# A change to a kernel

A Trainium2 kernel in raw Bass. Each change is traced through the code before it is run; then its result is given, and at the end why.

## The inputs

From the reference program:

~~~python
D_MODEL = 1024
BATCH = 1
SEQ = 1024
DEPTH = 2
DEC_BATCH = 8
DEC_SEQ = 16
PAST_LEN = 256
CHUNK = 64
Q_BLOCK = 128
HEAD_DIM = 64
FOX_HEADS = 4
FOX_DIM = FOX_HEADS * HEAD_DIM
FORGET_BIAS_INIT = 3.0
MLA_HEADS = 8
MLA_NOPE = 64
MLA_ROPE = 32
MLA_V = 64
MLA_Q_RANK = 256
MLA_KV_RANK = 128
MLA_DIM = MLA_HEADS * MLA_V
ROPE_THETA = 10000.0
SWA_HEADS = 4
SWA_KV_HEADS = 2
SWA_DIM = SWA_HEADS * HEAD_DIM
WINDOW = 128
WINDOW_CHUNKS = WINDOW // CHUNK
REL_BUCKETS = 32
REL_MAX_DIST = 128
D_MIX = FOX_DIM + MLA_DIM + SWA_DIM
D_FF = 4 * D_MODEL
SPLIT_SIZES = (FOX_DIM, FOX_DIM, FOX_DIM, FOX_HEADS,
               MLA_Q_RANK, MLA_KV_RANK, MLA_ROPE,
               SWA_DIM, SWA_KV_HEADS * HEAD_DIM, SWA_KV_HEADS * HEAD_DIM)
D_IN = sum(SPLIT_SIZES)
NEG_INF = -1e30
EPS = 1e-6
kernel_name = 'hybrid_fox_mla_swa_stream_step'
_drawn_inputs = setup_inputs
def setup_inputs(seed: int = 0) -> dict:
    key = jax.random.key(seed)
    ks = jax.random.split(key, 23)
    nrm = lambda k, shape, scale=1.0: scale * jax.random.normal(k, shape, jnp.float32)
    swa_len = min(WINDOW, PAST_LEN)
    return {
        'x_prompt': nrm(ks[0], (BATCH, SEQ, D_MODEL)),
        'x_sample': nrm(ks[1], (DEC_BATCH, DEC_SEQ, D_MODEL)),
        'cache_fox_k': nrm(ks[2], (DEPTH, DEC_BATCH, PAST_LEN, FOX_HEADS, HEAD_DIM)),
        'cache_fox_v': nrm(ks[3], (DEPTH, DEC_BATCH, PAST_LEN, FOX_HEADS, HEAD_DIM)),
        'cache_fox_logf': jax.nn.log_sigmoid(FORGET_BIAS_INIT + nrm(ks[4], (DEPTH, DEC_BATCH, PAST_LEN, FOX_HEADS))),
        'cache_mla_ckv': nrm(ks[5], (DEPTH, DEC_BATCH, PAST_LEN, MLA_KV_RANK)),
        'cache_mla_krope': nrm(ks[6], (DEPTH, DEC_BATCH, PAST_LEN, MLA_ROPE)),
        'cache_swa_k': nrm(ks[7], (DEPTH, DEC_BATCH, swa_len, SWA_KV_HEADS, HEAD_DIM)),
        'cache_swa_v': nrm(ks[8], (DEPTH, DEC_BATCH, swa_len, SWA_KV_HEADS, HEAD_DIM)),
        'w_in': nrm(ks[9], (DEPTH, D_MODEL, D_IN), D_MODEL ** -0.5),
        'b_forget': FORGET_BIAS_INIT + nrm(ks[10], (DEPTH, FOX_HEADS), 0.5),
        'g_q_a': 1.0 + nrm(ks[11], (DEPTH, MLA_Q_RANK), 0.05),
        'w_uq': nrm(ks[12], (DEPTH, MLA_Q_RANK, MLA_HEADS * (MLA_NOPE + MLA_ROPE)), MLA_Q_RANK ** -0.5),
        'g_kv_a': 1.0 + nrm(ks[13], (DEPTH, MLA_KV_RANK), 0.05),
        'w_ukv': nrm(ks[14], (DEPTH, MLA_KV_RANK, MLA_HEADS * (MLA_NOPE + MLA_V)), MLA_KV_RANK ** -0.5),
        'swa_sinks': nrm(ks[15], (DEPTH, SWA_HEADS), 0.5),
        'w_out': nrm(ks[16], (DEPTH, D_MIX, D_MODEL), D_MIX ** -0.5),
        'g_attn': 1.0 + nrm(ks[17], (DEPTH, D_MODEL), 0.05),
        'g_mlp': 1.0 + nrm(ks[18], (DEPTH, D_MODEL), 0.05),
        'w_up': nrm(ks[19], (DEPTH, D_MODEL, D_FF), D_MODEL ** -0.5),
        'w_down': nrm(ks[20], (DEPTH, D_FF, D_MODEL), D_FF ** -0.5),
        'rel_bias': nrm(ks[21], (REL_BUCKETS, SWA_HEADS), 0.5),
        'g_final': 1.0 + nrm(ks[22], (D_MODEL,), 0.05),
    }
def setup_inputs(seed=0):
    import zlib
    import numpy as np
    out = dict(_drawn_inputs(seed))
    spreads = {}
    factors = {'g_q_a': 8.0, 'swa_sinks': 38.98}
    for name, (base, spread) in spreads.items():
        noise = np.random.default_rng([zlib.crc32(name.encode()), seed]).standard_normal(out[name].shape)
        drawn = base * np.exp(spread * noise) if base else spread * noise
        out[name] = __import__('jax').numpy.asarray(drawn.astype(out[name].dtype))
    for name, factor in factors.items():
        out[name] = (out[name] * factor).astype(out[name].dtype)
    return out
~~~

## The kernel

This version passes the check below. Parts that the changes do not touch are left out, as marked.

~~~python
from contextlib import ExitStack
import concourse.bass as bass
from concourse import mybir
ALU = mybir.AluOpType
ACT = mybir.ActivationFunctionType
AX_X = mybir.AxisListType.X
F32 = mybir.dt.float32
F32R = mybir.dt.float32r
BF16 = mybir.dt.bfloat16
P = 128
D = 1024
DEPTH = 2
NPT = 8
NT = NPT + 1
TOK = NT * P
KC = D // P
STREAMS, NEW = 8, 16
HD = 64
FOX_H, MLA_H, SWA_H = 4, 8, 4
ROPE, QR, KVR = 32, 256, 128
QK_M = HD + ROPE
FF = 4 * D
NEG = -1e30
EPS = 1e-6
SLABS_IN = [(0, 512), (512, 260), (772, 416), (1188, 512)]
D_IN = 1700
FSLAB = 512
NSLAB = FF // FSLAB
# ... lines 29 to 31 left out
PC_OUT = 8
# ... lines 33 to 65 stand in the diff
    def __init__(self, sem, per_layer, before=0):
        self.sem, self.per_layer, self.before = sem, per_layer, before
    def at(self, layer, k):
        return layer * self.per_layer + (k + self.before)
class Chain:
    def __init__(self, eng, steps, layer):
        self.eng, self.steps, self.layer, self.k = eng, steps, layer, 0
    def link(self, ins):
        self.k += 1
        ins.then_inc(self.steps.sem, 1)
        self.eng.wait_ge(self.steps.sem, self.steps.at(self.layer, self.k))
    def close(self):
        assert self.k == self.steps.per_layer, (self.steps.sem, self.k)
def hybrid_step(nc, a, c, o):
    (y_p, y_s, fk_p, fv_p, lf_p, ckv_p, kr_p, sk_p, sv_p, fk_s, fv_s, lf_s, ckv_s, kr_s, sk_s, sv_s) = o
    with ExitStack() as ctx:
        first = 16512
        def at(name, offset, shape, dt=F32):
            return nc.alloc_sbuf_tensor_at(name, shape, dt, offset=first + offset)
        RING = 0
        RAW = RING + NSLOT * 8192
        HT = RAW + 2 * 4096
        Z = HT + 2 * KC * TOK * 4
# ... lines 89 to 96 left out
        def keep(name, shape, dt=F32):
            n = 2 if dt == BF16 else 4
            for s in shape[1:]:
                n *= s
            t = at(name, top[0], shape, dt)
            top[0] += (n + 31) // 32 * 32
            assert top[0] <= END, (top[0], END)
            return t
        identF = keep("identF", [P, P])
        identB = keep("identB", [P, P], BF16)
        cmaskB = keep("cmaskB", [P, P], BF16)
        mmaskB = keep("mmaskB", [P, P], BF16)
# ... lines 109 to 112 left out
        mhalf = keep("mhalf", [P, 2 * NT])
        one = keep("one", [P, 1])
        epsc = keep("epsc", [P, 2 * NT])
# ... lines 116 to 126 stand in the diff
        logf = keep("logf", [P, NT, FOX_H])
        NRM = Z + 41472
        LATT = NRM + 20480
        qkTf = at("qkTf", Z, [P, 4, TOK])
        Vf = at("Vf", Z + 18432, [P, NT, 256])
        qkTs = at("qkTs", Z + 27648, [P, 3, TOK])
# ... lines 133 to 148 left out
        kTm = at("kTm", HT, [QK_M, MLA_H, NPT * P])
        Vm = at("Vm", HT + 32768, [P, NPT, 512])
        nb8 = at("nb8", HT + 49152, [P, FOX_H, NPT * P])
        bias8 = at("bias8", HT + 65536, [P, SWA_H, 256])
        cs = at("cs", HT + 69632, [P, NT, 2, 16])
        kpeTs = at("kpeTs", HT + 70784, [P, P])
        pbuf = [at(f"pbuf{i}", RING + i * 4096, [P, NPT * P]) for i in range(3)]
        lb = [at(f"lb{i}", RING + i * 2048, [P, FOX_H, P]) for i in range(2)]
        krt = at("krt", RING + 8192, [P, 2, NT, 16])
        ptb = [at(f"ptb{i}", RING + 12288 + i * 2048, [P, 512]) for i in range(2)]
# ... lines 159 to 161 left out
        qTm = [at(f"qTm{i}", RING + 24576 + i * 4096, [QK_M, MLA_H, P]) for i in range(2)]
        omix = [at(f"omix{i}", RING + 32768 + i * 4096, [P, D]) for i in range(2)]
# ... lines 164 to 190 left out
        ps = ctx.enter_context(nc.psum_tensor("ps", [P, 8 * 512], F32))
        def bank(i, n=1):
            return ps[:, i * 512:(i + n) * 512]
# ... lines 194 to 204 left out
        xs_d = nc.dram_tensor("residual_scratch", [NT, P, D], F32).ap()
# ... lines 206 to 209 left out
        def signal(name, per_layer, before=0):
            return Signal(ctx.enter_context(nc.semaphore(name)), per_layer, before)
# ... lines 212 to 248 left out
        sc_mm = signal("scores_ready", len(UNITS))
        sm_done = signal("probs_ready", len(UNITS))
        max_done = signal("max_done", NATTN)
# ... lines 252 to 258 stand in the diff
        mix_out = [signal(f"mix_out{i}", 16 * NPT // 2) for i in range(2)]
# ... lines 260 to 270 left out
        sexp = signal("stream_probs_ready", NI)
        snorm = signal("stream_probs_normalised", NI)
        spt = signal("stream_probs_transposed", NI)
        spt_ev = signal("stream_probsT_copied", NI)
        spv = signal("stream_values_product", NI)
        acc_ev = signal("stream_out_copied", 3)
# ... lines 277 to 283 stand in the diff
        m_lo = signal("mixT_lo", NT)
        out_mm = signal("out_product", 18)
# ... lines 286 to 298 stand in the diff
        dve_chain = signal("dve_chain", DVE_CHAIN)
        pool_chain = signal("pool_chain", POOL_CHAIN)
        toks = [slice(t * P, (t + 1) * P) for t in range(NT)]
        def in_piece(l, s, j):
            c0, w = SLABS_IN[s]
# ... lines 304 to 331 left out
        def _(sp):
            def load(dst, src, sem):
                sp.dma_start(dst, src).then_inc(sem.sem, 16)
# ... lines 335 to 353 left out
            with sp.Fori(0, DEPTH) as l:
# ... lines 355 to 388 left out
                sp.wait_ge(z_ev.sem, z_ev.at(l, 36))
# ... lines 390 to 393 left out
                sp.wait_ge(kr_ok.sem, kr_ok.at(l, 1))
                load(kr_p[l, 0].rearrange("(t p) d -> p t d", p=P), zc[:, 0:NPT, 384:416], prep_out)
                load(kr_s[l].rearrange("s q d -> (s q) d"), zc[:, NPT, 384:416], prep_out)
                sp.wait_ge(lat_ok.sem, lat_ok.at(l, NT))
                load(ckv_p[l, 0].rearrange("(t p) d -> p t d", p=P), zc[:, 0:NPT, 256:384], prep_out)
                load(ckv_s[l].rearrange("s q d -> (s q) d"), zc[:, NPT, 256:384], prep_out)
                sp.wait_ge(lf_ok.sem, lf_ok.at(l, 1))
                load(lf_p[l, 0].rearrange("(t p) h -> p t h", p=P), logf[:, 0:NPT, :], prep_out)
                load(lf_s[l].rearrange("s q h -> (s q) h"), logf[:, NPT, :], prep_out)
# ... lines 403 to 409 stand in the diff
                load(kr_c[:].rearrange("p s a d -> p (s a) d"),
# ... lines 411 to 423 left out
                sp.wait_ge(mixs_ok.sem, mixs_ok.at(l, 1))
                sp.wait_ge(prep_out.sem, prep_out.at(l, 16 * 10))
                for i in range(2):
                    sp.wait_ge(mix_out[i].sem, mix_out[i].at(l, 16 * NPT // 2))
                    sp.wait_ge(stg_out[i].sem, stg_out[i].at(l, stg_out[i].per_layer))
                load(mixin[0][:], mix_d[0], mixin_in[0])
                load(mixin[1][:], mix_d[1], mixin_in[1])
# ... lines 431 to 437 stand in the diff
                for t in range(2, NPT):
                    sp.wait_ge(m_tp.sem, m_tp.at(l, t - 1))
# ... lines 440 to 448 left out
                with sp.Fori(0, NSLAB - 1) as s:
# ... lines 450 to 456 stand in the diff
            yp = y_p.rearrange("b (t p) d -> (b t) p d", p=P)
            for t in range(NT):
                sp.wait_ge(fin["yF_done"].sem, t + 1)
                load(yp[t] if t < NPT else y_s.rearrange("s q d -> (s q) d"), h2buf[t % 2][:], fin[f"yF_out{t % 2}"])
            sp.wait_ge(fin["yF_out0"].sem, 16 * 5)
            sp.wait_ge(fin["yF_out1"].sem, 16 * 4)
            sp.wait_ge(prep_out.sem, prep_out.at(DEPTH - 1, 160))
            for i in range(2):
                sp.wait_ge(stg_out[i].sem, stg_out[i].at(DEPTH - 1, stg_out[i].per_layer))
        @block.gpsimd
        def _(pool):
# ... lines 468 to 472 left out
            with pool.Fori(0, DEPTH) as l:
                chain = Chain(pool, pool_chain, l)
# ... lines 475 to 515 left out
        def _(act):
# ... lines 517 to 519 left out
            nc.scalar.copy(mmaskB[:], constB[:]).then_inc(pro.sem, 1)
# ... lines 521 to 524 left out
            with act.Fori(0, DEPTH) as l:
                chain = Chain(act, act_chain, l)
                def hi(i, slot, w, freed, turn=0):
                    for sem, value in freed:
# ... lines 529 to 531 left out
                def square(t, src, scale, junk, out, done):
                    nc.scalar.activation(junk, src, ACT.Square, scale=scale, accum_out=out).then_inc(done.sem, 1)
# ... lines 534 to 540 stand in the diff
                def norm1(t):
# ... lines 542 to 622 left out
                for i in range(len(UNITS) + LAG):
                    if i >= LAG and is_attn(i - LAG):
                        for ch, blocks in chunks_of(i - LAG):
                            if ch % 2:
                                act.wait_ge(pt_mm.sem, pt_mm.at(l, ch + 1))
                                if ch >= 2:
                                    act.wait_ge(pv_mm.sem, pv_mm.at(l, ch - 1))
# ... lines 630 to 636 stand in the diff
                            nc.scalar.copy(qtok[:].rearrange("p (b g) d -> p b (g d)", b=2),
                                           S.rearrange("p (b n) -> p b n", b=2)[:, :, 0:384]).then_inc(sm_done.sem, 1)
                        elif kind == "q2":
                            act.wait_ge(sc_mm.sem, sc_mm.at(l, i + 1))
                            nc.scalar.copy(qTm[t % 2][:], S[0:QK_M, :].rearrange("p (h n) -> p h n", h=MLA_H)
# ... lines 642 to 656 stand in the diff
                for i in range(2):
# ... lines 658 to 661 left out
                for i in range(NI + 3):
# ... lines 663 to 673 left out
                            nc.scalar.copy(kc[0:ROPE, 256:512], kt[0:ROPE, 256:512]).then_inc(skt_ev.sem, 1)
# ... lines 675 to 690 stand in the diff
                        if kind == "mla":
                            nc.scalar.copy(olT[:].rearrange("p h s q -> p s h q"),
                                           bank(6, 2).rearrange("p (s h q) -> p s h q", s=STREAMS, h=MLA_H)
# ... lines 694 to 716 left out
                for t in range(NT + 2):
# ... lines 718 to 724 left out
                    if t >= 2:
                        act.wait_ge(tp2.sem, tp2.at(l, t - 1))
                        nc.scalar.copy(hT_hi[:, :, toks[t - 2]],
                                       bank(2 * (t % 2), 2).rearrange("p (k n) -> p k n", k=KC)).then_inc(hi2.sem, 1)
# ... lines 729 to 751 stand in the diff
                            if not (last and n >= 6):
                                split(n)
                with act.Fori(0, NSLAB - 1) as s:
                    turn(s, last=False)
# ... lines 756 to 762 stand in the diff
                                     accum_out=msq[:, t:t + 1]).then_inc(fin["msqF_done"].sem, 1)
        @block.vector
        def _(dve):
            dve.sem_inc(dn_ev.sem, 1)
            dve.wait_ge(const_in.sem, 16 * 6)
            nc.vector.tensor_copy(relbb[:], relb[:].unsqueeze(2).broadcast_to([32, SWA_H, P])).then_inc(pro_dve.sem, 1)
# ... lines 769 to 771 left out
            nc.vector.tensor_tensor(bias_t[:], bias_t[:], band[:].unsqueeze(1).broadcast_to([P, SWA_H, 256]),
                                    ALU.add).then_inc(pro_dve.sem, 1)
            nc.vector.tensor_copy(tab_t[:, :, 0:128], bias_rows[:, 0:128].unsqueeze(1).broadcast_to([P, 4, 128]))
            for s in range(STREAMS):
                rows = slice(64 * (s % 2), 64 * (s % 2) + 64)
# ... lines 777 to 779 left out
            with dve.Fori(0, DEPTH) as l:
                chain = Chain(dve, dve_chain, l)
# ... lines 782 to 840 left out
                for t in range(NT):
# ... lines 842 to 847 left out
                    if t < NPT:
# ... lines 849 to 852 left out
                        else:
                            dve.wait_ge(nb_ok.sem, nb_ok.at(l, t))
                            carry = nb8[:, :, t * P - 1:t * P].broadcast_to([P, FOX_H, P])
                            nc.vector.tensor_tensor(nb8[:, :, toks[t]], src, carry, ALU.add).then_inc(nb_ok.sem, 1)
# ... lines 857 to 860 left out
                for i in range(len(UNITS) + LAG):
                    if i >= LAG and is_attn(i - LAG):
                        for ch, blocks in chunks_of(i - LAG):
                            if ch % 2 == 0:
                                dve.wait_ge(pt_mm.sem, pt_mm.at(l, ch + 1))
                                if ch >= 2:
                                    dve.wait_ge(pv_mm.sem, pv_mm.at(l, ch - 1))
# ... lines 868 to 874 stand in the diff
                            q1, q2 = qtok[:, :, HD:HD + 16], qtok[:, :, HD + 16:HD + 32]
                            cos = cs[:, t, 0, :].unsqueeze(1).broadcast_to([P, MLA_H, 16])
# ... lines 877 to 880 left out
                            chain.link(nc.vector.tensor_tensor(q2, q2, cos, ALU.mult))
                            nc.vector.tensor_tensor(q1, q1, ropet[:, 1], ALU.subtract)
# ... lines 883 to 918 stand in the diff
                    dve.wait_ge(mix_out[i].sem, mix_out[i].at(l, 16 * NPT // 2))
# ... lines 920 to 927 left out
                for h in range(4):
                    r, g = h % 2, h // 2
                    rows = slice(64 * r, 64 * r + 64)
                    nc.vector.tensor_copy(qbdf[rows, g, :, h, :],
                                          qkTf[rows, g, new].rearrange("p (s q) -> p s q", s=STREAMS))
                    rows = slice(64 * g, 64 * g + 64)
# ... lines 934 to 942 left out
                for i in range(NI + 3):
# ... lines 944 to 961 stand in the diff
                        S = bank(2 + n % 2)
                        if kind == "swa":
# ... lines 964 to 973 stand in the diff
                        n = i - 2
                        w = 256 if ITEMS[n][0] == "swa" else 384
# ... lines 976 to 980 left out
# ... lines 981 to 991 stand in the diff
                    add_out(0, t)
                dve.wait_ge(g2_in.sem, g2_in.at(l, 16))
                for t in range(NT + 2):
# ... lines 995 to 998 left out
# ... lines 999 to 1016 stand in the diff
                    turn(s)
                chain.close()
            dve.wait_ge(fin["g_final_in"].sem, 16)
            for t in range(NT):
                dve.wait_ge(fin["rstdF_done"].sem, t + 1)
                nc.vector.scalar_tensor_tensor(h2buf[t % 2][:], x[:, t, :], rstd[:, t:t + 1], g2_bc[:], ALU.mult,
                                               ALU.mult).then_inc(fin["yF_done"].sem, 1)
        @block.tensor
        def _(pe):
            pe.sem_inc(dn_mm.sem, 1)
# ... lines 1027 to 1038 left out
            with pe.Fori(0, DEPTH) as l:
# ... lines 1040 to 1120 left out
                pe.wait_ge(nb_ok.sem, nb_ok.at(l, NPT))
# ... lines 1122 to 1128 stand in the diff
                    if kind == "q1":
# ... lines 1130 to 1135 left out
                    if kind == "q2":
                        pe.wait_ge(rope_ok.sem, rope_ok.at(l, t + 1))
                        for hh in range(MLA_H):
                            last = pe.transpose(S[0:QK_M, hh * P:(hh + 1) * P], qtok[:, hh, :], identF[:])
# ... lines 1140 to 1191 stand in the diff
                    if attn:
                        probs_transposes(i - LAG)
# ... lines 1194 to 1198 left out
                pe.wait_ge(sm_done.sem, sm_done.at(l, len(UNITS)))
# ... lines 1200 to 1230 left out
                def stream_scores(i):
                    kind, p = ITEMS[i]
                    kc = kcT[i % 2]
                    S = bank(2 + i % 2)
# ... lines 1235 to 1241 left out
                    def add(out, lhs, rhs, start=False, stop=False):
# ... lines 1243 to 1284 left out
                        pe.wait_ge(acc_ev.sem, acc_ev.at(l, 1 if kind == "swa" else 2))
# ... lines 1286 to 1325 left out
                for n in range(2 * NT):
                    half, t = divmod(n, NT)
# ... lines 1328 to 1334 left out
                    if half == 1 and t >= 2:
                        tp_h2(t - 2)
# ... lines 1337 to 1342 stand in the diff
                            if j >= 2:
# ... lines 1344 to 1348 left out
                            pe.wait_ge(lo_done.sem, ready)
# ... lines 1350 to 1356 stand in the diff
                                      [(wh[:, k * P:(k + 1) * P], wl[:, k * P:(k + 1) * P], hT_hi[:, k, cols],
                                        hT_lo[:, k, cols]) for k in range(KC)], up_mm)
                    for i in range(18):
                        t, half = divmod(i, 2)
# ... lines 1361 to 1371 stand in the diff
                                        w_lo[j][:, cols]) for j in range(4)], dn_mm)
# ... lines 1373 to 1383 left out
def shape_constants():
# ... lines 1385 to 1388 left out
    row = np.arange(P)[:, None]
# ... lines 1390 to 1409 left out
    inv = f32(10000.0) ** (f32(-2.0) * np.arange(16, dtype=f32) / f32(ROPE))
# ... lines 1411 to 1413 left out
def kernel(**inputs):
# ... lines 1415 to 1419 left out
    for name in _INS:
        arr = _np.ascontiguousarray(inputs[name])
        arrays[f"in_{name}_dram"] = arr
        ins[name] = nc.dram_tensor(f"in_{name}_dram", arr.shape, mybir.dt.from_np(arr.dtype), kind="ExternalInput").ap()
# ... lines 1424 to 1432 left out
~~~

## The check

Each version is built for the chip and then run in the instruction-level simulator with its race detector on. The run must end, and the outputs must be finite and agree with the reference within bounds. A version can fail by a data race, a semaphore race, a deadlock, NaN or inf, wrong values, a read of memory that it has not written, or a refusal by the build. The simulator fills memory that was never written with NaN and refuses most reads of bytes that still belong to an earlier tile.

## Change 1, to the kernel above

~~~diff
--- before.py
+++ after.py
@@ -33,33 +33,46 @@
 PC_SLAB = 8
 PC = PC_IN + PC_OUT + PC_SLAB * NSLAB
 NSLOT = 6
+HEADS = {"fox": FOX_H, "swa": SWA_H, "mla": MLA_H}
+LAG = 2
+def key_tiles(kind, t):
+    return list(range(max(0, t - 1), t + 1)) if kind == "swa" else list(range(t + 1))
+def head_stride(kind, t):
+    w = P * len(key_tiles(kind, t))
+    return w if w <= 256 else 512 * ((w + 511) // 512)
+def tile_units(kind, t):
+    n = min(HEADS[kind], 1024 // head_stride(kind, t))
+    return [(kind, t, h, n) for h in range(0, HEADS[kind], n)]
 UNITS = []
 for _t in range(NPT):
-    UNITS += [("q1", _t, 0), ("fox", _t, 0), ("fox", _t, 1), ("q2", _t, 0), ("fox", _t, 2), ("fox", _t, 3)]
-    UNITS += [("swa", _t, h) for h in range(SWA_H)] + [("mla", _t, h) for h in range(MLA_H)]
-UNITS += [("q1", NPT, 0), ("q2", NPT, 0)]
-LAG = 2
+    _rest = tile_units("fox", _t) + tile_units("swa", _t)
+    _rest = [("q1", _t, 0, 0)] + _rest[:2] + [("q2", _t, 0, 0)] + _rest[2:]
+    if _t == NPT - 1:
+        _rest[-2:-2] = [("q1", NPT, 0, 0)]
+        _rest.append(("q2", NPT, 0, 0))
+    UNITS += _rest + tile_units("mla", _t)
 def is_attn(u):
-    return UNITS[u][0] in ("fox", "swa", "mla")
+    return UNITS[u][3] > 0
 def key_blocks(u):
-    kind, t, _ = UNITS[u]
-    return list(range(max(0, t - 1), t + 1)) if kind == "swa" else list(range(t + 1))
+    return key_tiles(UNITS[u][0], UNITS[u][1])
 ATTN, CHUNK0 = {}, {}
 _chunks = 0
 for _u in range(len(UNITS)):
     if is_attn(_u):
         ATTN[_u] = len(ATTN)
         CHUNK0[_u] = _chunks
-        _chunks += (len(key_blocks(_u)) + 3) // 4
+        _chunks += (len(key_blocks(_u)) * UNITS[_u][3] + 3) // 4
 NATTN, NCHUNK = len(ATTN), _chunks
-ACT_CHAIN, DVE_CHAIN, POOL_CHAIN = 1, 348, 2 * NT + 1
 UNIT_OF = {a: u for u, a in ATTN.items()}
-assert NCHUNK % 2 == 0
+TILE_END = [sum(1 for u in ATTN if UNITS[u][1] <= _t) for _t in range(NPT)]
 def chunks_of(u):
-    blocks = key_blocks(u)
+    blocks = [(g, b) for g in range(UNITS[u][3]) for b in key_blocks(u)]
     return [(CHUNK0[u] + i, blocks[4 * i:4 * i + 4]) for i in range((len(blocks) + 3) // 4)]
 ITEMS = [("fox", p) for p in range(4)] + [("swa", p) for p in range(4)] + [("mla", s) for s in range(STREAMS)]
 NI = len(ITEMS)
+NSWA = sum(1 for u in ATTN if UNITS[u][0] == "swa")
+ACT_CHAIN, POOL_CHAIN = 1, 2 * NT + 1
+DVE_CHAIN = 6 + 2 * NT + (2 * NATTN + NSWA) + (2 * NI + 4)
 SCALE64 = HD ** -0.5
 SCALE_M = QK_M ** -0.5
 class Signal:
@@ -116,11 +129,11 @@
         b_bc = keep("b_bc", [P, FOX_H])
         sink_bc = keep("sink_bc", [P, SWA_H])
         sink_rows = keep("sink_rows", [P, 1])
-        mx = keep("mx", [P, 4])
-        negm = keep("negm", [P, 4])
-        den = keep("den", [P, 4])
-        es = keep("es", [P, 4])
-        rinv = keep("rinv", [P, 4])
+        mx = keep("mx", [P, 4, 8])
+        negm = keep("negm", [P, 4, 8])
+        den = keep("den", [P, 4, 8])
+        es = keep("es", [P, 4, 8])
+        rinv = keep("rinv", [P, 4, 8])
         ffz = keep("ffz", [P, NT, FOX_H])
         ff_t = keep("ff_t", [P, NT, FOX_H])
         ff_l = keep("ff_l", [P, NT, FOX_H])
@@ -252,7 +265,7 @@
         has_waited = signal("dve_has_waited", 0)
         rope_ok = signal("q_rotated", NT)
         pt_mm = signal("probs_transposed", NCHUNK)
-        pt_dve = signal("probsT_copied_dve", NCHUNK // 2)
+        pt_dve = signal("probsT_copied_dve", (NCHUNK + 1) // 2)
         pt_act = signal("probsT_copied_act", NCHUNK // 2)
         pv_mm = signal("values_product", NCHUNK)
         o_ev = signal("head_out_done", NATTN)
@@ -277,7 +290,7 @@
         ol_mm = signal("stream_latent_out_product", 1)
         mixs_ok = signal("stream_mix_done", 1)
         mixin_in = [signal(f"mixin_in{i}", 16 * 4) for i in range(2)]
-        x_in = signal("x_in", 16 * NT)
+        x_in = [signal(f"x_in{t}", 16) for t in range(NT)]
         g2_in = signal("g2_in", 16)
         m_tp = signal("mix_transposed", NPT)
         m_hi = signal("mixT_hi", NT)
@@ -286,13 +299,13 @@
         out_ev = signal("out_added", 18)
         ss2, rs2, h2, tp2, hi2, lo2 = [signal(n, NT) for n in
                                        ("msq2_done", "rstd2_done", "h2_done", "h2_transposed", "hT2_hi", "hT2_lo")]
-        up_mm = signal("up_product", 12 * NSLAB)
-        up_relu = signal("up_relu", 12 * NSLAB)
-        up_sq = signal("up_squared_hi", 12 * NSLAB)
-        up_a = signal("up_squared", 12 * NSLAB)
-        up_lo = signal("up_squared_lo", 12 * NSLAB)
-        dn_mm = signal("down_product", 18 * NSLAB, before=1)
-        dn_ev = signal("down_added", 18 * NSLAB, before=1)
+        up_mm = signal("up_product", 12)
+        up_relu = signal("up_relu", 12)
+        up_sq = signal("up_squared_hi", 12)
+        up_a = signal("up_squared", 12)
+        up_lo = signal("up_squared_lo", 12)
+        dn_mm = signal("down_product", 18, before=1)
+        dn_ev = signal("down_added", 18, before=1)
         xs_out = signal("x_out", 16 * NT, before=32)
         fin = {n: signal(n, 0) for n in ("g_final_in", "msqF_done", "rstdF_done", "yF_done", "yF_out0", "yF_out1")}
         act_chain = signal("act_chain", ACT_CHAIN)
@@ -403,7 +416,7 @@
                 for j in range(2):
                     piece(PC_IN + j, out_piece(l, 0, j))
                 for t in range(NPT):
-                    sp.wait_ge(o_ev.sem, o_ev.at(l, 16 * (t + 1)))
+                    sp.wait_ge(o_ev.sem, o_ev.at(l, TILE_END[t]))
                     load(mix_d[t], omix[t % 2][:], mix_out[t % 2])
                 for s in range(STREAMS):
                     load(ckv_c[:, s], a["cache_mla_ckv"][l, s].rearrange("(a p) d -> p a d", p=P), cache_in)
@@ -431,7 +444,7 @@
                 piece(PC_IN + 2, out_piece(l, 0, 2))
                 piece(PC_IN + 3, out_piece(l, 0, 3))
                 for t in range(NT):
-                    load(x[:, t, :], xs_d[t], x_in)
+                    load(x[:, t, :], xs_d[t], x_in[t])
                 load(g2_bc[:], a["g_mlp"][l].unsqueeze(0).broadcast_to([P, D]), g2_in)
                 piece(PC_IN + 4, out_piece(l, 1, 0))
                 piece(PC_IN + 5, out_piece(l, 1, 1))
@@ -450,7 +463,7 @@
                     turn(s, last=False)
                 turn(NSLAB - 1, last=True)
                 for t in range(NT):
-                    sp.wait_ge(dn_ev.sem, dn_ev.at(l, 18 * (NSLAB - 1) + 2 * t + 2))
+                    sp.wait_ge(dn_ev.sem, dn_ev.at(l * NSLAB + (NSLAB - 1), 2 * t + 2))
                     load(xs_d[t], x[:, t, :], xs_out)
             sp.wait_ge(xs_out.sem, xs_out.at(DEPTH, 0))
             load(g2_bc[:], gF_view, fin["g_final_in"])
@@ -534,7 +547,7 @@
                 def in_hi(i):
                     s, j = divmod(i, 4)
                     if i < NSLOT:
-                        freed = [(dn_mm, dn_mm.at(l, 0))]
+                        freed = [(dn_mm, dn_mm.at(l * NSLAB, 0))]
                     else:
                         freed = [(z_mm, z_mm.at(l, 9 * ((i - NSLOT) // 4 + 1)))]
                     hi(i, i % NSLOT, 2 * SLABS_IN[s][1], freed)
@@ -630,7 +643,7 @@
                                 w = len(blocks) * P
                                 nc.scalar.copy(ptb[1][:, 0:w], bank(5)[:, 0:w]).then_inc(pt_act.sem, 1)
                     if i < len(UNITS):
-                        kind, t, h = UNITS[i]
+                        kind, t, h0, heads = UNITS[i]
                         S = bank(2 * (i % 2), 2)
                         if kind == "q1":
                             act.wait_ge(sc_mm.sem, sc_mm.at(l, i + 1))
@@ -642,15 +655,17 @@
                                            ).then_inc(sm_done.sem, 1)
                         else:
                             n = ATTN[i]
-                            w = len(key_blocks(i)) * P
-                            c4 = slice(n % 4, n % 4 + 1)
-                            probs = pbuf[n % 3][:, 0:w]
+                            w, stride = len(key_blocks(i)) * P, head_stride(kind, t)
                             act.wait_ge(max_done.sem, max_done.at(l, n + 1))
                             if kind == "swa":
-                                nc.scalar.activation(es[:, c4], sink_bc[:, h:h + 1], ACT.Exp, bias=negm[:, c4])
-                            nc.scalar.activation(probs, S[:, 0:w] if kind == "mla" else probs, ACT.Exp,
-                                                 bias=negm[:, c4], scale=SCALE_M if kind == "mla" else 1.0,
-                                                 accum_out=den[:, c4]).then_inc(sm_done.sem, 1)
+                                nc.scalar.activation(es[:, n % 4, 0:heads], es[:, n % 4, 0:heads], ACT.Exp)
+                            for g in range(heads):
+                                probs = pbuf[n % 3][:, g * w:(g + 1) * w]
+                                last = nc.scalar.activation(
+                                    probs, S[:, g * stride:g * stride + w] if kind == "mla" else probs, ACT.Exp,
+                                    bias=negm[:, n % 4, g:g + 1], scale=SCALE_M if kind == "mla" else 1.0,
+                                    accum_out=den[:, n % 4, g:g + 1])
+                            last.then_inc(sm_done.sem, 1)
                 act.wait_ge(cache_in.sem, cache_in.at(l, cache_in.per_layer))
                 nc.scalar.copy(maskF[:], maskF_f[:])
                 nc.scalar.copy(winM[:], winM_f[:]).then_inc(st_act.sem, 1)
@@ -675,16 +690,16 @@
                     if 1 <= i <= NI:
                         n = i - 1
                         kind = ITEMS[n][0]
-                        c4 = slice(n % 4, n % 4 + 1)
+                        c4 = (slice(None), n % 4, slice(0, 1))
                         w = 256 if kind == "swa" else 384
                         probs = pbuf[n % 3][:, 0:w]
                         act.wait_ge(smax.sem, smax.at(l, n + 1))
                         if kind == "swa":
-                            nc.scalar.activation(es[:, c4], sink_rows[:, 0:1], ACT.Exp, bias=negm[:, c4])
+                            nc.scalar.activation(es[c4], sink_rows[:, 0:1], ACT.Exp, bias=negm[c4])
                         nc.scalar.activation(probs, probs if kind == "swa" else bank(2 + n % 2)[:, 0:w], ACT.Exp,
-                                             bias=negm[:, c4],
+                                             bias=negm[c4],
                                              scale={"fox": SCALE64, "swa": 1.0, "mla": SCALE_M}[kind],
-                                             accum_out=den[:, c4]).then_inc(sexp.sem, 1)
+                                             accum_out=den[c4]).then_inc(sexp.sem, 1)
                     if i >= 3 and (i - 3 == NI - 1 or ITEMS[i - 3][0] != ITEMS[i - 2][0]):
                         act.wait_ge(spv.sem, spv.at(l, i - 2))
                         kind = ITEMS[i - 3][0]
@@ -729,23 +744,24 @@
                 for j in range(2):
                     hi(MLP0 + j, 4 + j, 1024, [(out_mm, out_mm.at(l, 18))])
                 def turn(s, last):
+                    T = l * NSLAB + s
                     def split(n):
                         kind, j = TURN[n]
                         if kind == "d":
-                            freed = [(dn_mm, dn_mm.at(l, 0) + s * 18)]
+                            freed = [(dn_mm, dn_mm.at(T, 0))]
                         elif kind == "u":
-                            freed = [(up_mm, up_mm.at(l, 3 * (j - 1)) + s * 12)]
+                            freed = [(up_mm, up_mm.at(T, 3 * (j - 1)))]
                         else:
-                            freed = [(up_mm, up_mm.at(l, 3 * (j + 3)) + s * 12)]
+                            freed = [(up_mm, up_mm.at(T, 3 * (j + 3)))]
                         hi(MLP0 + 2 + n, mlp_slot(kind, j), 1024, freed, turn=s)
                     after = {0: [0], 1: [1], 2: [2], 3: [3], 4: [4], 5: [5], 8: [6], 11: [7]}
                     for i in range(12):
                         j, g = divmod(i, NG)
-                        act.wait_ge(up_mm.sem, up_mm.at(l, i + 1) + s * 12)
+                        act.wait_ge(up_mm.sem, up_mm.at(T, i + 1))
                         if i >= 2:
-                            act.wait_ge(up_lo.sem, up_lo.at(l, i - 1) + s * 12)
+                            act.wait_ge(up_lo.sem, up_lo.at(T, i - 1))
                         nc.scalar.activation(rbuf[i % 2][:], bank(i % 4)[:, 0:TOKG], ACT.Relu).then_inc(up_relu.sem, 1)
-                        act.wait_ge(up_relu.sem, up_relu.at(l, i + 1) + s * 12)
+                        act.wait_ge(up_relu.sem, up_relu.at(T, i + 1))
                         nc.scalar.activation(aT_hi[:, j, g * TOKG:(g + 1) * TOKG], rbuf[i % 2][:],
                                              ACT.Square).then_inc(up_sq.sem, 1)
                         for n in after.get(i, ()):
@@ -756,7 +772,7 @@
                 turn(NSLAB - 1, last=True)
                 chain.close()
             for t in range(NT):
-                act.wait_ge(dn_ev.sem, dn_ev.at(DEPTH, 0))
+                act.wait_ge(dn_ev.sem, dn_ev.at(DEPTH * NSLAB, 0))
                 if t >= 2:
                     act.wait_ge(fin[f"yF_out{t % 2}"].sem, 16 * (t // 2))
                 nc.scalar.activation(h2buf[t % 2][:], x[:, t, :], ACT.Square, scale=D ** -0.5,
@@ -868,7 +884,7 @@
                                 w = len(blocks) * P
                                 nc.vector.tensor_copy(ptb[0][:, 0:w], bank(4)[:, 0:w]).then_inc(pt_dve.sem, 1)
                     if i < len(UNITS):
-                        kind, t, h = UNITS[i]
+                        kind, t, h0, heads = UNITS[i]
                         S = bank(2 * (i % 2), 2)
                         if kind == "q1":
                             dve.wait_ge(sm_done.sem, sm_done.at(l, i + 1))
@@ -883,36 +899,45 @@
                             nc.vector.tensor_tensor(q2, q2, ropet[:, 0], ALU.add).then_inc(rope_ok.sem, 1)
                         elif kind != "q2":
                             n = ATTN[i]
-                            w = len(key_blocks(i)) * P
-                            c4 = slice(n % 4, n % 4 + 1)
+                            w, stride = len(key_blocks(i)) * P, head_stride(kind, t)
+                            m, nm = mx[:, n % 4, 0:heads], negm[:, n % 4, 0:heads]
                             dve.wait_ge(sc_mm.sem, sc_mm.at(l, i + 1))
                             if n >= 3:
                                 dve.wait_ge(pt_mm.sem, pt_mm.at(l, chunks_of(UNIT_OF[n - 3])[-1][0] + 1))
                             if kind == "mla":
-                                chain.link(nc.vector.tensor_reduce(mx[:, c4], S[:, 0:w], AX_X, ALU.max))
+                                scores = S[:, 0:heads * stride].rearrange("p (g n) -> p g n", g=heads)[:, :, 0:w]
+                                chain.link(nc.vector.tensor_reduce(m, scores, AX_X, ALU.max))
                             else:
                                 dve.sem_inc(has_waited.sem, 1)
-                                table = nb8[:, h, 0:w] if kind == "fox" else bias8[:, h, 256 - w:256]
-                                chain.link(nc.vector.tensor_tensor_reduce(
-                                    pbuf[n % 3][:, 0:w], S[:, 0:w], table, SCALE64,
-                                    -3e38 if kind == "fox" else sink_bc[:, h:h + 1], ALU.add, ALU.max, mx[:, c4]))
-                            nc.vector.tensor_scalar(negm[:, c4], mx[:, c4], -SCALE_M if kind == "mla" else -1.0,
+                                for g in range(heads):
+                                    h = h0 + g
+                                    table = nb8[:, h, 0:w] if kind == "fox" else bias8[:, h, 256 - w:256]
+                                    last = nc.vector.tensor_tensor_reduce(
+                                        pbuf[n % 3][:, g * w:(g + 1) * w], S[:, g * stride:g * stride + w], table,
+                                        SCALE64, -3e38 if kind == "fox" else sink_bc[:, h:h + 1], ALU.add, ALU.max,
+                                        mx[:, n % 4, g:g + 1])
+                                chain.link(last)
+                            if kind == "swa":
+                                nc.vector.tensor_tensor(es[:, n % 4, 0:heads], sink_bc[:, 0:heads], m, ALU.subtract)
+                            nc.vector.tensor_scalar(nm, m, -SCALE_M if kind == "mla" else -1.0,
                                                     None, ALU.mult).then_inc(max_done.sem, 1)
                     if i >= LAG and is_attn(i - LAG):
                         u = i - LAG
-                        kind, t, h = UNITS[u]
+                        kind, t, h0, heads = UNITS[u]
                         n = ATTN[u]
-                        c4 = slice(n % 4, n % 4 + 1)
+                        sums, inv = den[:, n % 4, 0:heads], rinv[:, n % 4, 0:heads]
                         dve.wait_ge(sm_done.sem, sm_done.at(l, u + 1))
                         if kind == "swa":
-                            chain.link(nc.vector.tensor_tensor(den[:, c4], den[:, c4], es[:, c4], ALU.add))
-                        chain.link(nc.vector.reciprocal(rinv[:, c4], den[:, c4]))
+                            chain.link(nc.vector.tensor_tensor(sums, sums, es[:, n % 4, 0:heads], ALU.add))
+                        chain.link(nc.vector.reciprocal(inv, sums))
                         dve.wait_ge(pv_mm.sem, pv_mm.at(l, chunks_of(u)[-1][0] + 1))
-                        if n % 16 == 0 and t >= 2:
+                        if t >= 2 and n == TILE_END[t - 1]:
                             dve.wait_ge(mix_out[t % 2].sem, mix_out[t % 2].at(l, 16 * (t // 2)))
-                        c0 = {"fox": 0, "mla": 256, "swa": 768}[kind] + h * HD
-                        nc.vector.tensor_scalar(omix[t % 2][:, c0:c0 + HD], bank(6 + n % 2)[:, 0:HD], rinv[:, c4],
-                                                None, ALU.mult).then_inc(o_ev.sem, 1)
+                        c0 = {"fox": 0, "mla": 256, "swa": 768}[kind] + h0 * HD
+                        nc.vector.tensor_tensor(omix[t % 2][:, c0:c0 + heads * HD].rearrange("p (g d) -> p g d", g=heads),
+                                                bank(6 + n % 2)[:, 0:heads * HD].rearrange("p (g d) -> p g d", g=heads),
+                                                inv.unsqueeze(2).broadcast_to([P, heads, HD]),
+                                                ALU.mult).then_inc(o_ev.sem, 1)
                 dve.wait_ge(cache_in.sem, cache_in.at(l, cache_in.per_layer))
                 dve.wait_ge(sm_done.sem, sm_done.at(l, len(UNITS)))
                 for i in range(2):
@@ -944,18 +969,18 @@
                     if 2 <= i < NI + 2:
                         n = i - 2
                         kind = ITEMS[n][0]
-                        c4 = slice(n % 4, n % 4 + 1)
+                        c4 = (slice(None), n % 4, slice(0, 1))
                         w = 256 if kind == "swa" else 384
                         dve.wait_ge(sexp.sem, sexp.at(l, n + 1))
                         if kind == "swa":
-                            chain.link(nc.vector.tensor_tensor(den[:, c4], den[:, c4], es[:, c4], ALU.add))
-                        chain.link(nc.vector.reciprocal(rinv[:, c4], den[:, c4]))
-                        nc.vector.tensor_scalar(pbuf[n % 3][:, 0:w], pbuf[n % 3][:, 0:w], rinv[:, c4], None,
+                            chain.link(nc.vector.tensor_tensor(den[c4], den[c4], es[c4], ALU.add))
+                        chain.link(nc.vector.reciprocal(rinv[c4], den[c4]))
+                        nc.vector.tensor_scalar(pbuf[n % 3][:, 0:w], pbuf[n % 3][:, 0:w], rinv[c4], None,
                                                 ALU.mult).then_inc(snorm.sem, 1)
                     if 1 <= i <= NI:
                         n = i - 1
                         kind, p = ITEMS[n]
-                        c4 = slice(n % 4, n % 4 + 1)
+                        c4 = (slice(None), n % 4, slice(0, 1))
                         dve.wait_ge(ssc.sem, ssc.at(l, n + 1))
                         if n >= 3:
                             dve.wait_ge(spt.sem, spt.at(l, n - 2))
@@ -964,10 +989,10 @@
                             dve.sem_inc(has_waited.sem, 1)
                             chain.link(nc.vector.tensor_tensor_reduce(
                                 pbuf[n % 3][:, 0:256], S[:, 0:256], tabS[:, p, :], SCALE64, sink_rows[:, 0:1],
-                                ALU.add, ALU.max, mx[:, c4]))
+                                ALU.add, ALU.max, mx[c4]))
                         else:
-                            chain.link(nc.vector.tensor_reduce(mx[:, c4], S[:, 0:384], AX_X, ALU.max))
-                        nc.vector.tensor_scalar(negm[:, c4], mx[:, c4],
+                            chain.link(nc.vector.tensor_reduce(mx[c4], S[:, 0:384], AX_X, ALU.max))
+                        nc.vector.tensor_scalar(negm[c4], mx[c4],
                                                 {"fox": -SCALE64, "swa": -1.0, "mla": -SCALE_M}[kind], None,
                                                 ALU.mult).then_inc(smax.sem, 1)
                     if 2 <= i < NI + 2:
@@ -981,11 +1006,12 @@
                 dve.wait_ge(mixs_ok.sem, mixs_ok.at(l, 1))
                 def add_out(half, t):
                     n = half * NT + t
+                    if half == 0:
+                        dve.wait_ge(x_in[t].sem, x_in[t].at(l, 16))
                     dve.wait_ge(out_mm.sem, out_mm.at(l, n + 1))
                     xs = x[:, t, half * 512:(half + 1) * 512]
                     nc.vector.tensor_tensor(xs, bank(4 + n % 4), xs, ALU.add).then_inc(out_ev.sem, 1)
                 hT_low(0, mix_source(0), m_hi, m_lo)
-                dve.wait_ge(x_in.sem, x_in.at(l, 16 * NT))
                 for t in range(NT):
                     if t + 1 < NT:
                         hT_low(t + 1, mix_source(t + 1), m_hi, m_lo)
@@ -999,18 +1025,19 @@
                     if t >= 2:
                         hT_low(t - 2, tbank(t - 2), hi2, lo2)
                 def turn(s):
+                    T = l * NSLAB + s
                     for i in range(12):
                         j, g = divmod(i, NG)
                         r = rbuf[i % 2][:]
                         cols = slice(g * TOKG, (g + 1) * TOKG)
-                        dve.wait_ge(up_sq.sem, up_sq.at(l, i + 1) + s * 12)
+                        dve.wait_ge(up_sq.sem, up_sq.at(T, i + 1))
                         nc.vector.tensor_tensor(r, r, r, ALU.mult).then_inc(up_a.sem, 1)
-                        dve.wait_ge(up_a.sem, up_a.at(l, i + 1) + s * 12)
+                        dve.wait_ge(up_a.sem, up_a.at(T, i + 1))
                         nc.vector.tensor_tensor(aT_lo[:, j, cols], r, aT_hi[:, j, cols],
                                                 ALU.subtract).then_inc(up_lo.sem, 1)
                     for i in range(18):
                         t, half = divmod(i, 2)
-                        dve.wait_ge(dn_mm.sem, dn_mm.at(l, i + 1) + s * 18)
+                        dve.wait_ge(dn_mm.sem, dn_mm.at(T, i + 1))
                         xs = x[:, t, half * 512:(half + 1) * 512]
                         nc.vector.tensor_tensor(xs, bank(4 + i % 4), xs, ALU.add).then_inc(dn_ev.sem, 1)
                 with dve.Fori(0, NSLAB) as s:
@@ -1122,7 +1149,7 @@
                 pe.wait_ge(kv_dve.sem, kv_dve.at(l, 12))
                 pe.wait_ge(kv_act.sem, kv_act.at(l, 12))
                 def scores(u):
-                    kind, t, h = UNITS[u]
+                    kind, t, h0, heads = UNITS[u]
                     S = bank(2 * (u % 2), 2)
                     if u >= 2:
                         pe.wait_ge(sm_done.sem, sm_done.at(l, u - 1))
@@ -1140,52 +1167,55 @@
                         last.then_inc(sc_mm.sem, 1)
                         return
                     blocks = key_blocks(u)
-                    k0, w = blocks[0] * P, len(blocks) * P
-                    if kind == "fox":
-                        rows = slice(64 * (h % 2), 64 * (h % 2) + 64)
-                        q, keys, mask = qkTf[rows, h // 2, toks[t]], qkTf[rows, 2 + h // 2, :], cmaskB
-                    elif kind == "swa":
-                        rows = slice(64 * (h // 2), 64 * (h // 2) + 64)
-                        q, keys, mask = qkTs[rows, h % 2, toks[t]], qkTs[rows, 2, :], None
-                    else:
-                        q, keys, mask = qTm[t % 2][:, h, :], kTm[:, h, :], mmaskB
-                        if h == 0:
-                            pe.wait_ge(sm_done.sem, sm_done.at(l, UNITS.index(("q2", t, 0)) + 1))
-                    for c0 in range(0, w, 512):
-                        c1 = min(w, c0 + 512)
-                        masked = mask is not None and c1 == w
-                        last = pe.matmul(S[:, c0:c1], q, keys[:, k0 + c0:k0 + c1], start=True, stop=not masked)
-                        if masked:
-                            last = pe.matmul(S[:, w - P:w], identB[:], mask[:], start=False, stop=True)
+                    k0, w, stride = blocks[0] * P, len(blocks) * P, head_stride(kind, t)
+                    if kind == "mla" and h0 == 0:
+                        pe.wait_ge(sm_done.sem, sm_done.at(l, UNITS.index(("q2", t, 0, 0)) + 1))
+                    for g in range(heads):
+                        h = h0 + g
+                        if kind == "fox":
+                            rows = slice(64 * (h % 2), 64 * (h % 2) + 64)
+                            q, keys, mask = qkTf[rows, h // 2, toks[t]], qkTf[rows, 2 + h // 2, :], cmaskB
+                        elif kind == "swa":
+                            rows = slice(64 * (h // 2), 64 * (h // 2) + 64)
+                            q, keys, mask = qkTs[rows, h % 2, toks[t]], qkTs[rows, 2, :], None
+                        else:
+                            q, keys, mask = qTm[t % 2][:, h, :], kTm[:, h, :], mmaskB
+                        for c0 in range(0, w, 512):
+                            c1 = min(w, c0 + 512)
+                            masked = mask is not None and c1 == w
+                            out = S[:, g * stride:g * stride + w]
+                            last = pe.matmul(out[:, c0:c1], q, keys[:, k0 + c0:k0 + c1], start=True, stop=not masked)
+                            if masked:
+                                last = pe.matmul(out[:, w - P:w], identB[:], mask[:], start=False, stop=True)
                     last.then_inc(sc_mm.sem, 1)
                 def probs_transposes(u):
                     n = ATTN[u]
                     pe.wait_ge(sm_done.sem, sm_done.at(l, u + 1))
-                    k0 = key_blocks(u)[0]
+                    tiles = key_blocks(u)
                     for ch, blocks in chunks_of(u):
                         if ch >= 2:
                             done = pt_act if ch % 2 else pt_dve
                             pe.wait_ge(done.sem, done.at(l, ch // 2))
-                        for i, b in enumerate(blocks):
-                            last = pe.transpose(bank(4 + ch % 2)[:, i * P:(i + 1) * P],
-                                                pbuf[n % 3][:, (b - k0) * P:(b - k0 + 1) * P], identF[:])
+                        for i, (g, b) in enumerate(blocks):
+                            c0 = (g * len(tiles) + b - tiles[0]) * P
+                            last = pe.transpose(bank(4 + ch % 2)[:, i * P:(i + 1) * P], pbuf[n % 3][:, c0:c0 + P],
+                                                identF[:])
                         last.then_inc(pt_mm.sem, 1)
                 def values(u):
-                    kind, t, h = UNITS[u]
+                    kind, t, h0, heads = UNITS[u]
                     n = ATTN[u]
-                    out = bank(6 + n % 2)[:, 0:HD]
                     if n >= 2:
                         pe.wait_ge(o_ev.sem, o_ev.at(l, n - 1))
                     every = key_blocks(u)
                     for ch, blocks in chunks_of(u):
                         done = pt_act if ch % 2 else pt_dve
                         pe.wait_ge(done.sem, done.at(l, ch // 2 + 1))
-                        for i, b in enumerate(blocks):
+                        for i, (g, b) in enumerate(blocks):
                             vals = {"fox": Vf, "swa": Vs, "mla": Vm}[kind]
-                            vh = h // 2 if kind == "swa" else h
+                            vh = (h0 + g) // 2 if kind == "swa" else h0 + g
                             v = vals[:, b, vh * HD:(vh + 1) * HD]
-                            last = pe.matmul(out, ptb[ch % 2][:, i * P:(i + 1) * P], v, start=(b == every[0]),
-                                             stop=(b == every[-1]))
+                            last = pe.matmul(bank(6 + n % 2)[:, g * HD:(g + 1) * HD], ptb[ch % 2][:, i * P:(i + 1) * P],
+                                             v, start=(b == every[0]), stop=(b == every[-1]))
                         last.then_inc(pv_mm.sem, 1)
                 for i in range(len(UNITS) + LAG):
                     attn = i >= LAG and is_attn(i - LAG)
@@ -1337,6 +1367,7 @@
                 tp_h2(NT - 2)
                 tp_h2(NT - 1)
                 def turn(s, first):
+                    T = l * NSLAB + s
                     for i in range(12):
                         j, g = divmod(i, NG)
                         if g == 0:
@@ -1350,7 +1381,7 @@
                         if first and i == 0:
                             pe.wait_ge(lo2.sem, lo2.at(l, NT))
                         if i >= 4:
-                            pe.wait_ge(up_relu.sem, up_relu.at(l, i - 3) + s * 12)
+                            pe.wait_ge(up_relu.sem, up_relu.at(T, i - 3))
                         wh, wl = w_hi[4 + j % 2], w_lo[4 + j % 2]
                         cols = slice(g * TOKG, (g + 1) * TOKG)
                         split_product(bank(i % 4)[:, 0:TOKG],
@@ -1361,11 +1392,11 @@
                         if i == 0:
                             pe.wait_ge(lo_done.sem, lo_done.at(l, piece_index("d", 3) + 1) + s * PC_SLAB)
                         if half == 0 and t % 3 == 0:
-                            pe.wait_ge(up_lo.sem, up_lo.at(l, 10 + t // 3) + s * 12)
+                            pe.wait_ge(up_lo.sem, up_lo.at(T, 10 + t // 3))
                         if i < 4:
-                            pe.wait_ge(dn_ev.sem, dn_ev.at(l, 0) + s * 18)
+                            pe.wait_ge(dn_ev.sem, dn_ev.at(T, 0))
                         else:
-                            pe.wait_ge(dn_ev.sem, dn_ev.at(l, i - 3) + s * 18)
+                            pe.wait_ge(dn_ev.sem, dn_ev.at(T, i - 3))
                         cols = slice(half * 512, (half + 1) * 512)
                         split_product(bank(4 + i % 4),
                                       [(aT_hi[:, j, toks[t]], aT_lo[:, j, toks[t]], w_hi[j][:, cols],
~~~

### Trace

1. The hunks, in order.
- `UNITS` packs several heads per unit; `TILE_END`, `chunks_of` over (head, block), `DVE_CHAIN` becomes a formula.
- `mx`, `negm`, `den`, `es`, `rinv` grow to [P, 4, 8].
- `pt_dve` count becomes `(NCHUNK + 1) // 2`.
- `x_in` becomes nine semaphores.
- `up_*`, `dn_*` count per slab turn.
- SP: `o_ev` wait at `TILE_END[t]`, `x_in[t]` loads, `dn_ev` wait.
- ACT: `in_hi` wait; per-head Exp, in-place Exp of `es`; stream `c4`; MLP turn with `T`; final `dn_ev` wait.
- DVE: per-head reduce, new subtract into `es`, broadcast normalise of bank 6/7 into `omix`; stream `c4`; `add_out`; turn.
- PE: `scores` into banks 0-3 with `stride`, `probs_transposes`, `values` into banks 6/7; turn.

2. Unit counts. `head_stride` for fox and mla: t=0 128, t=1 256, t=2,3 512, t≥4 1024. For swa: 128 at t=0, else 256.
- fox units per tile: 1, 1, 2, 2, 4, 4, 4, 4, total 22.
- swa: one unit of 4 heads per tile, h0 = 0, total 8.
- mla: 1, 2, 4, 4, 8, 8, 8, 8, total 43.
- NATTN = 73, `TILE_END` = 3, 7, 14, 21, 34, 47, 60, 73.
- Tile 0: u0 q1, u1 fox (h 0-3), u2 swa, u3 q2, u4 mla (8 heads).

3. `DVE_CHAIN`. The old 348 must fit the formula with 128 units and 32 swa: 6 + 18 + (256 + 32) + 36 = 348. New: 6 + 18 + (146 + 8) + 36 = 214. The printed loop links once after the reduce, once after the reciprocal, and once more for swa, which is 154. `chain.close()` agrees.

4. Chunks. fox: 1+2+4+4+8·4 = 43. swa: 1+14 = 15. mla: 2+4+8+8+16·4 = 86. NCHUNK = 144 is even, so the dropped assert changes nothing: both `pt_dve` and `pt_act` count 72.

5. Shapes. `pbuf` is 1024 wide; heads·w is at most 8·128, 4·256, 2·512 or 1024. At t=2, w=384 sits at offsets 0 and 512, so no matmul crosses a bank. `values` writes at most 8·64 = 512 columns. `sink_bc[:, 0:heads]` is right because swa always has h0 = 0. The `keep` growth is 5 × (128 − 32) = 480 bytes; `END` is left out, so the total cannot be formed.

6. MLP signals. `dn_mm.at(T, 0)` = 18·(8l+s) + 1, equal to the old 144l + 1 + 18s. `up_mm.at(T, k)` = 96l + 12s + k matches likewise. `dn_ev.at(16, 0)` = 289 equals the old `at(2, 0)`. No value moves.

7. `x_in[t]`. Each load has its own semaphore and `add_out(0, t)` waits for 16(l+1). Half 1 follows half 0 on DVE, behind that wait. Eight more semaphores are taken; the full list is left out.

8. Accumulation flags with heads sharing a bank. The Trainium skill, "PSUM — Partial Sum Buffer", warns that two groups open at once in one bank × quadrant cannot both use `first_mm`. In `scores`, head g's start matmul and its mask matmul both come before head g+1's start. In `values`, blocks are ordered g-major, so group g ends before g+1 starts. Only bits are cleared, and finished data stays. No two groups are open together.

9. Row tiles in `scores`. For fox, `rows = slice(64 * (h % 2), 64 * (h % 2) + 64)` selects both `q` and `keys`. Unit u1 has S = `bank(2, 2)`, stride 128:
- g=0: rows 0:64, bank 2 columns 0:128, then mask matmul with `identB[:]`.
- g=1: rows 64:128, bank 2 columns 128:256.
- g=2: rows 0:64, columns 256:384. g=3: rows 64:128, columns 384:512.
Unit u2 (swa, t=0) has S = `bank(0, 2)`, `mask` None, rows `64 * (h // 2)`:
- g=0, 1: rows 0:64, bank 0 columns 0:256.
- g=2, 3: rows 64:128, bank 0 columns 256:512.
Do these need a wait? The Trainium skill, "TensorE: Matmul & The Clock Gate", states that the row tile follows the operands' start partition and that matmuls in distinct row groups run concurrently. The PSUM page quoted in step 8 states that different row tiles cannot access one bank at the same time, that software must synchronise them, and that this was measured to raise the collision error. Every output here covers 128 partitions, so all four quadrants overlap. The loop `for g in range(heads)` holds no wait; only `last.then_inc(sc_mm.sem, 1)` follows it. In u2, g=1 and g=2 are adjacent instructions from different row tiles into bank 0. In u1 the full-height mask matmul stands between them, but it carries no semaphore. Before the change each unit held one head, neighbours alternated bank pairs, and a pair was reused only behind `sm_done.at(l, u - 1)`. This is a PSUM bank conflict, at u2 plainly and possibly already at u1. Swa at t≥1 puts g=0,1 in one bank and g=2,3 in the next, which is clean.

10. New DVE subtract into `es`. It reads `mx` behind `chain.link(last)`. It has no `then_inc`; the next instruction, `tensor_scalar(nm, m, ...)`, increments `max_done`, and ACT reads `es` after that wait. ACT's in-place Exp of `es` likewise signals only through the later `last.then_inc(sm_done.sem, 1)`. The order rests on a later instruction of the same strict-FIFO queue. The earlier reader of that `es` slot is a chain-linked add. All four columns are written before the Exp reads them, and sink − max ≤ 0 keeps the Exp finite.

11. `omix` and `qtok`. `n == TILE_END[t - 1]` is the first attention unit of tile t (7 for t=2), which waits for `mix_out[0]` at 16. The moved q1 of tile 8 sits many units after q2 of tile 7. Its q2 writes `qTm[0]` while mla tile 7 reads `qTm[1]`; tile 6's mla scores are behind `sc_mm`. At t=0,1, q1 and q2 stay three units apart and mla waits on q2's `sm_done`. Lines 1130 to 1135 are left out.

12. Rings. `pbuf[n % 3]` waits for the last chunk of unit n−3. `negm` slot n%4 is reused after `sc_mm` of a unit that waited on `sm_done` of u−2. Bank 6/7 reuse waits on `o_ev.at(l, n - 1)`. DVE reads one PSUM input in the normalise, with `inv` in SBUF.

13. Weighing. Counts, flags and shapes close. Step 9 is present on every schedule in layer 0, tile 0: matmuls from row tiles 0:64 and 64:128 write one bank with nothing between them. Step 10's trailing increments are a lesser risk of the same class. The run should stop on the bank conflict before any output is compared.

Verdict before the run: it fails with a data race (chance of passing: 22 in 100).

### Result

The version failed with a data race.

~~~text
PsumBankConflict: PSUM bank conflict (core 0): PE WRITE(ps) and the earlier PE WRITE(ps) both use PSUM bank 2, partitions 0-31, and nothing orders them: the earlier instruction is PE instruction #1100 and engine PE is only synchronized with PE instructions through #1095. PSUM collision: two Tensor Engine matmuls from different row tiles (stationary operands at SBUF partitions 0 and 64, tiling mode 64x128) write the same PSUM bank quadrant (partitions 0-127 and 0-127) without ordering. The PE array runs different row tiles of one tiling mode concurrently; on trn2 this is NRT error 1004 (PSUM_COLLISION) at 4 or more fp32 columns per matmul and silently wrong sums at 1-2 columns.
Prior Instruction I-7573 :  PE Matmult out=[dt.float32@ps_set+1024:[[4096, 128], [1, 128]]] in=[dt.float32@qkTf_88_set+2304:[[4608, 64], [1, 128]], dt.float32@qkTf_88_set:[[4608, 64], [1, 128]]] start_tensor_calc=True stop_tensor_calc=False tile_size=(64, 128) tile_position=(0, 0) 
Current Instruction I-7575 :  PE Matmult out=[dt.float32@ps_set+1152:[[4096, 128], [1, 128]]] in=[dt.float32@qkTf_88_set+297216:[[4608, 64], [1, 128]], dt.float32@qkTf_88_set+294912:[[4608, 64], [1, 128]]] start_tensor_calc=True stop_tensor_calc=False tile_size=(64, 128) tile_position=(64, 0) 
~~~

## Trying a fix

Step 9 already found this fault. Its u1 case is the reported pair: I-7573 (head 0, row tile 0) and I-7575 (head 1, row tile 64) in bank 2. PE is synchronized only through #1095, before #1100. Its u2 case needs the same cure.

~~~diff
--- before.py
+++ after.py
@@ -41,4 +41,11 @@
     w = P * len(key_tiles(kind, t))
     return w if w <= 256 else 512 * ((w + 511) // 512)
+def head_col(kind, t, g):
+    stride = head_stride(kind, t)
+    if kind == "fox":
+        return g % 2 * 512 + g // 2 * stride
+    if kind == "swa":
+        return g // 2 * 512 + g % 2 * stride
+    return g * stride
 def tile_units(kind, t):
     n = min(HEADS[kind], 1024 // head_stride(kind, t))
@@ -913,6 +920,7 @@
                                     h = h0 + g
                                     table = nb8[:, h, 0:w] if kind == "fox" else bias8[:, h, 256 - w:256]
+                                    col = head_col(kind, t, g)
                                     last = nc.vector.tensor_tensor_reduce(
-                                        pbuf[n % 3][:, g * w:(g + 1) * w], S[:, g * stride:g * stride + w], table,
+                                        pbuf[n % 3][:, g * w:(g + 1) * w], S[:, col:col + w], table,
                                         SCALE64, -3e38 if kind == "fox" else sink_bc[:, h:h + 1], ALU.add, ALU.max,
                                         mx[:, n % 4, g:g + 1])
@@ -1184,5 +1192,6 @@
                             c1 = min(w, c0 + 512)
                             masked = mask is not None and c1 == w
-                            out = S[:, g * stride:g * stride + w]
+                            col = head_col(kind, t, g)
+                            out = S[:, col:col + w]
                             last = pe.matmul(out[:, c0:c1], q, keys[:, k0 + c0:k0 + c1], start=True, stop=not masked)
                             if masked:
~~~

Fox heads 0 and 2 now share one bank and heads 1 and 3 the other; swa splits 0, 1 from 2, 3. Each bank sees one 64-row tile per unit, and reuse waits on `sm_done`. Counts and `pbuf` offsets stay. New risk: u1 now touches bank 3 before the first `u >= 2` wait; the `kv_dve` and `kv_act` waits likely cover its earlier use. A hidden later fault is the larger doubt. Chance of passing: 77 in 100.

The patched version passed the check.

The pass confirms that one 64-row tile per bank removes the reported conflict and lets the run end; the patched version was not run on a chip. It cures the fault: no wait is added, and all heads stay packed. It gives up only the one-bank layout of the fox and swa units at t=0. The `swa` branch was not tested alone. The bank 3 remark in the forecast guesses at left-out lines, as its "likely" says.

## Why change 1 failed

The rule is from the Trainium skill, "PSUM — Partial Sum Buffer": different row tiles must not access one bank at the same time, and software must synchronise them. The full-height mask matmul between two heads supplies no such order to the race detector. Before the change, one head per unit, alternating bank pairs and the wait on `sm_done.at(l, u - 1)` protected these lines. A chip would be harmed at u2, with error 1004 at 128 columns if the writes overlap (not run).

The trace in hindsight. The forecast before the first run was right. Step 9 decided it, with the right rule and the right layout of u1. It ranked swa unit u2 "plainly" and u1 only "possibly"; the message names u1, so for the race detector the mask matmul does not order the pair. The u2 conflict in bank 0 was not reached in the failing run; the patched version removes it too, placing g=2,3 at columns 512 and 640. Step 9 did not list the fox unit of tile 1: its stride of 256 put heads 0 and 1 in one bank and heads 2 and 3 in the other, again from different row tiles, and the `fox` branch of `head_col` separates these as well. One sentence of step 11 is false: the moved q1 of tile 8 does not sit many units after q2 of tile 7. `_rest[-2:-2]` puts it before the last fox unit, two units after that q2. That had no part in this failure. Step 10's doubt, `es` signalled by a later instruction, concerns lines that the patched version keeps, and the check accepted them. Steps 5, 7 and 11 rested partly on left-out lines (`END`, the semaphore list, q1's matmuls).

To carry over. When a change packs several matmul outputs into one PSUM region, list each matmul's operand start partition, tiling mode and output bank, and check that matmuls from different row tiles of one tiling mode that write the same quadrants get different banks, or a wait or an explicit drain between them. For the race detector an intervening full-height matmul does not count as that order.
